# A change to a kernel

A Trainium2 kernel in Tile for eight cores. Each change is traced through the code before it is run; then its result is given, and at the end why.

## The inputs

From the reference program:

~~~python
D_MODEL = 1024
BATCH = 1
SEQ = 1024
DEPTH = 1
GRID_W = 64
CTX_LEN = 256
N_MIXERS = 2
M_HEADS = 4
M_DV = D_MODEL // M_HEADS
M_DK = M_DV // 2
M_CHUNK = 128
M_PROJ = 2 * M_HEADS * M_DK + 2 * M_HEADS * M_DV + 4 * M_HEADS
F_GROUPS = 8
F_GROUP_DIM = D_MODEL // F_GROUPS
FFN_DIM = 2816
CONV_W = 3
EPS = 1e-6
kernel_name = "hybrid_mlstm_fourier_dit_block"
_drawn_inputs = setup_float32
def setup_float32(seed: int = 0) -> dict:
    key = jax.random.key(0)
    ks = jax.random.split(key, 24)
    D, F = D_MODEL, FFN_DIM
    NA = (DEPTH + N_MIXERS - 1) // N_MIXERS
    NB = DEPTH // N_MIXERS
    nrm = jax.random.normal
    x = nrm(ks[0], (BATCH, SEQ, D), jnp.float32)
    c = nrm(ks[1], (BATCH, D), jnp.float32)
    ctx = nrm(ks[2], (BATCH, CTX_LEN, D), jnp.float32)
    c_ctx = nrm(ks[3], (D,), jnp.float32)
    ada_w = nrm(ks[4], (DEPTH, D, 6 * D), jnp.float32) * D ** -0.5
    ada_b = 0.02 * nrm(ks[5], (DEPTH, 6 * D), jnp.float32)
    pre_mix_g = 1.0 + 0.05 * nrm(ks[6], (DEPTH, D), jnp.float32)
    post_mix_g = 1.0 + 0.05 * nrm(ks[7], (DEPTH, D), jnp.float32)
    pre_ffn_g = 1.0 + 0.05 * nrm(ks[8], (DEPTH, D), jnp.float32)
    post_ffn_g = 1.0 + 0.05 * nrm(ks[9], (DEPTH, D), jnp.float32)
    ffn_up_w = nrm(ks[10], (DEPTH, D, 2 * F), jnp.float32) * D ** -0.5
    ffn_conv_w = nrm(ks[11], (DEPTH, CONV_W, F), jnp.float32) * CONV_W ** -0.5
    ffn_conv_b = 0.02 * nrm(ks[12], (DEPTH, F), jnp.float32)
    ffn_down_w = nrm(ks[13], (DEPTH, F, D), jnp.float32) * F ** -0.5
    m_in_w = nrm(ks[14], (NA, D, M_PROJ), jnp.float32) * D ** -0.5
    lin_b = 0.02 * nrm(ks[15], (NA, M_PROJ - 4 * M_HEADS), jnp.float32)
    f_base = jnp.linspace(3.0, 6.0, M_HEADS, dtype=jnp.float32)
    gn = 0.1 * nrm(ks[16], (NA, 4, M_HEADS), jnp.float32)
    gate_b = gn + jnp.stack([jnp.zeros_like(f_base), f_base, jnp.zeros_like(f_base), f_base])[None]
    m_in_b = jnp.concatenate([lin_b, gate_b.reshape(NA, 4 * M_HEADS)], axis=-1)
    m_norm_g = 1.0 + 0.05 * nrm(ks[17], (NA, M_HEADS * M_DV), jnp.float32)
    m_out_w = nrm(ks[18], (NA, M_HEADS * M_DV, D), jnp.float32) * (M_HEADS * M_DV) ** -0.5
    f_out_w = nrm(ks[19], (NB, D, D), jnp.float32) * D ** -0.5
    f_out_b = 0.02 * nrm(ks[20], (NB, D), jnp.float32)
    return {"x": x, "c": c, "ctx": ctx, "c_ctx": c_ctx,
            "ada_w": ada_w, "ada_b": ada_b,
            "pre_mix_g": pre_mix_g, "post_mix_g": post_mix_g,
            "pre_ffn_g": pre_ffn_g, "post_ffn_g": post_ffn_g,
            "ffn_up_w": ffn_up_w, "ffn_conv_w": ffn_conv_w, "ffn_conv_b": ffn_conv_b,
            "ffn_down_w": ffn_down_w,
            "m_in_w": m_in_w, "m_in_b": m_in_b, "m_norm_g": m_norm_g, "m_out_w": m_out_w,
            "f_out_w": f_out_w, "f_out_b": f_out_b}
def setup_float32(seed=0):
    import zlib
    import numpy as np
    out = dict(_drawn_inputs(seed))
    spreads = {}
    factors = {'ffn_conv_b': 7.751}
    for name, (base, spread) in spreads.items():
        noise = np.random.default_rng([zlib.crc32(name.encode()), seed]).standard_normal(out[name].shape)
        drawn = base * np.exp(spread * noise) if base else spread * noise
        out[name] = __import__('jax').numpy.asarray(drawn.astype(out[name].dtype))
    for name, factor in factors.items():
        out[name] = (out[name] * factor).astype(out[name].dtype)
    return out
def setup_inputs():
    return {k: jnp.asarray(v).astype(jnp.bfloat16) for k, v in setup_float32(0).items()}
~~~

## The kernel

This version passes the check below.

~~~python
import concourse.bass as bass
from concourse import libnrt, mybir
AX = ("core_a", "core_b", "hbm")
BF = mybir.dt.bfloat16
F32 = mybir.dt.float32
ACT = mybir.ActivationFunctionType
ALU = mybir.AluOpType
AXX = mybir.AxisListType.X
EPS = 1e-6
NEG = -1e30
def input_shard_spec():
    return {
        "c": (None, AX),
        "c_ctx": (AX,),
        "ada_w": (None, AX, None),
    }
def kernel(tc, ins, outs):
    nc = tc.nc
    out = outs[0]
    class Ordered:
        def __init__(self, engine):
            self.engine = engine
        def __getattr__(self, name):
            call = getattr(self.engine, name)
            def run(*args, **kw):
                done = call(*args, **kw)
                if hasattr(done, "ins"):
                    tc.keep_in_program_order(done)
                return done
            return run
    V, S, G, T, Y = (Ordered(e) for e in (nc.vector, nc.scalar, nc.gpsimd, nc.tensor, nc.sync))
    ds = bass.ds
    x, ctx = ins["x"], ins["ctx"]
    w_in, b_in = ins["m_in_w"], ins["m_in_b"]
    with tc.sbuf_pool(name="sb", bufs=1) as sb, tc.sbuf_pool(name="wk", bufs=4) as wk, tc.psum_pool(
        name="ps", bufs=6
    ) as psp, tc.psum_pool(name="pacc", bufs=1) as pacc:
        def ps(shape, dtype=F32):
            return psp.tile(shape, dtype, name="ps", tag="ps")
        def st(shape, dtype, name, tag=None):
            return sb.tile(shape, dtype, name=name, tag=tag or name)
        sync_dep = mybir.DependencyInfo(mybir.DependencyClass.Sync, mybir.DependencyReason.DATA)
        def after(ins_, first):
            tc.add_manual_dep(ins_.ins, first.ins.name, sync_dep, reason="hold")
            return ins_
        c2 = st([128, 2], BF, "c2")
        S.dma_start(out=c2[:, 0:1], in_=ins["c"][0].unsqueeze(1))
        S.dma_start(out=c2[:, 1:2], in_=ins["c_ctx"][:].unsqueeze(1))
        adaw = st([128, 6144], BF, "adaw")
        Y.dma_start(out=adaw[:, 0:2048], in_=ins["ada_w"][0, :, 0:2048])
        def rows(ap):
            return ap.rearrange("(a b) -> a b", b=128)
        vr = st([56, 128], BF, "vr")
        S.dma_start(out=vr[0:48, :], in_=rows(ins["ada_b"][0]))
        S.dma_start(out=vr[48:56, :], in_=rows(ins["pre_mix_g"][0]))
        S.preload_act_table_set("natural_log_exp_and_others")
        idf = st([128, 128], F32, "idf")
        G.memset(idf[:], 1.0)
        G.affine_select(out=idf[:], in_=idf[:], compare_op=ALU.is_equal, fill=0.0, base=0, pattern=[[-1, 128]], channel_multiplier=1)
        idb = st([128, 128], BF, "idb")
        G.tensor_copy(idb[:], idf[:])
        nidb = st([128, 128], BF, "nidb")
        onesf = st([128, 128], F32, "onesf")
        V.memset(onesf[:], 1.0)
        onesb = st([1, 128], BF, "onesb")
        V.memset(onesb[:], 1.0)
        mhalf = st([128, 6], F32, "mhalf")
        G.memset(mhalf[:], -0.5)
        stk = st([128, 3, 128], F32, "stk")
        V.memset(stk[:], 1.0)
        for a in range(3):
            sgn = 1 if a != 1 else -1
            G.affine_select(out=stk[:, a, :], in_=stk[:, a, :], compare_op=ALU.is_ge, fill=0.0, base=0, pattern=[[sgn, 128]], channel_multiplier=-sgn)
        G.tensor_scalar_mul(nidb[:], idf[:], -1.0)
        pid = nc.partition_id()
        hd = pid // 2
        par = pid % 2
        partner = hd * 2 + par * (-1) + 1
        xx = [st([128, 2, 2, 1024], BF, f"xx{n}", tag=f"w{n}") for n in range(3)]
        xt = [xx[i // 2][:, 0, i % 2] for i in range(6)]
        xs = [xx[i // 2][:, 1, i % 2] for i in range(6)]
        for i in range(4):
            Y.dma_start(
                out=xt[2 + i], in_=x[0, ds(128 * i + par * (512 + 128 * (3 - 2 * i)), 128), :]
            )
        for i in range(2):
            Y.dma_start(out=xt[i], in_=ctx[0, ds(128 * i + par * (128 * (1 - 2 * i)), 128), :])
        vr1 = st([28, 128], BF, "vr1")
        vr2 = st([88, 128], BF, "vr2")
        w3 = w_in[0].rearrange("(k p) n -> p k n", p=128)
        gw16 = st([128, 8, 16], BF, "gw16")
        wkk = st([128, 8, 128], BF, "wkk")
        wq = st([128, 8, 128], BF, "wq")
        wv = st([128, 8, 260], BF, "wv")
        wo = st([128, 8, 256], BF, "wo")
        Y.dma_start(out=gw16[:], in_=w3[:, :, 3072:3088])
        for h in range(2):
            Y.dma_start(out=wv[:, 4 * h : 4 * h + 4, 0:256], in_=w3[:, 4 * h : 4 * h + 4, ds(hd * 256 + 1024, 256)])
        brow = st([1, 516], BF, "brow")
        b16 = st([1, 16], BF, "b16")
        Y.dma_start(out=b16[:], in_=b_in[0:1, 3072:3088])
        Y.dma_start(out=brow[:, 0:256], in_=b_in[0:1, ds(hd * 256 + 1024, 256)])
        Y.dma_start(out=brow[:, 260:516], in_=b_in[0:1, ds(hd * 256 + 2048, 256)])
        Y.dma_start(out=vr1[26:27, :], in_=b_in[0:1, ds(hd * 128, 128)])
        Y.dma_start(out=vr1[27:28, :], in_=b_in[0:1, ds(hd * 128 + 512, 128)])
        for row, name in [(0, "pre_ffn_g"), (8, "post_mix_g"), (16, "post_ffn_g")]:
            Y.dma_start(out=vr1[row : row + 8, :], in_=rows(ins[name][0]))
        Y.dma_start(out=vr1[24:26, :], in_=rows(ins["m_norm_g"][0, ds(hd * 256, 256)]))
        tri = st([128, 2, 128], F32, "tri")
        msk = st([128, 2, 128], BF, "msk")
        G.tensor_copy(tri[:], stk[:, ds(par, 2), :])
        G.tensor_scalar(out=msk[:], in0=tri[:], scalar1=-1.0, scalar2=-NEG, op0=ALU.add, op1=ALU.mult)
        vv = st([128, 6, 257], BF, "vv")
        V.memset(vv[:, :, 256:257], 1.0)
        ex = st([128, 12], F32, "ex")
        V.memset(ex[:], 0.0)
        rm = st([128, 12], F32, "rm")
        V.memset(rm[:, 0:1], 0.0)
        V.memset(rm[:, 7:8], NEG)
        sq = st([128, 4, 3], F32, "sq")
        V.memset(sq[:], 0.0)
        def rsq(o, i, scale):
            G.tensor_scalar(out=o, in0=i, scalar1=scale, scalar2=EPS, op0=ALU.mult, op1=ALU.add)
            G.tensor_tensor(o, o, mhalf[:, 0 : o.shape[1]], op=ALU.pow)
        epsc = st([128, 1], F32, "epsc")
        V.memset(epsc[:], EPS)
        def rsa(o, i, scale):
            S.activation(o, i, ACT.Ln, scale=scale, bias=epsc[:])
            return S.activation(o, o, ACT.Exp, scale=-0.5)
        wout = [st([128, 4, 1024], BF, f"wout{i}", tag=f"w{9 + i}") for i in range(2)]
        xr = st([128, 1024], BF, "xr")
        u3 = ins["ffn_up_w"][0].rearrange("(k p) n -> p k n", p=128)
        d3 = ins["ffn_down_w"][0].rearrange("(f p) n -> p f n", p=128)
        pieces = [("u", q) for q in range(6)] + [("d", 0)]
        for g in (3, 4):
            pieces += [("u", 2 * g), ("u", 2 * g + 1), ("d", g - 2)]
        pieces += [("u", 10), ("d", 3), ("d", 4), ("d", 5)]
        slots = [f"w{i}" for i in (0, 1, 2, 3, 4, 5, 6, 7, 8, 9, 10, 0, 1, 2, 3, 4, 5)]
        fw = {}
        def load(n, gate=None):
            kind, q = pieces[n]
            t = st([128, 4096], BF, f"fw{n}", tag=slots[n])
            if kind == "u":
                v = t[:].rearrange("p (a k n) -> p a k n", a=2, k=8)
                d = [Y.dma_start(out=v[:, a], in_=u3[:, :, a * 2816 + q * 256 : a * 2816 + q * 256 + 256]) for a in range(2)]
            else:
                v = t[:].rearrange("p (f n) -> p f n", n=1024)
                d = [
                    Y.dma_start(out=v[:, 2 * h : 2 * h + 2], in_=d3[:, 4 * q + 2 * h : 4 * q + 2 * h + 2, :])
                    for h in range(2 if q < 5 else 1)
                ]
            if gate is not None:
                for i in d:
                    after(i, gate)
            fw[(kind, q)] = v
        adas = st([128, 96], F32, "adas")
        adr1 = st([128, 8, 32], F32, "adr1")
        adr2 = st([128, 8, 64], F32, "adr2")
        mx = st([128, 2], F32, "mx")
        mall = st([128, 8, 2], F32, "mall")
        stx = st([128, 258], BF, "stx")
        stall = st([128, 8, 258], BF, "stall")
        yT = st([128, 2, 512], BF, "yT")
        yall = st([128, 2, 8, 64], BF, "yall")
        V.memset(stx[:, 257:258], 0.0)
        fin = [st([128, 512], BF, f"fin{h}") for h in range(2)]
        fa = [st([128, 8, 512], BF, f"fa{h}") for h in range(2)]
        with tc.collective(
            replica_groups=[list(range(8))],
            shared_outs=[adr1[:], adr2[:], mall[:], stall[:], yall[:], fa[0][:], fa[1][:]],
            sems=7,
        ) as cc:
            sems = list(cc.sems)
            def bcast(o, i, **kw):
                s = sems.pop(0)
                inc = cc.remote_dma_broadcast_einops(o, i, remote_sem=s, **kw)
                tc.keep_in_program_order(cc.last_trigger)
                cc.wait_inc(s, inc, acquire=[o])
            ce = st([128, 2], F32, "ce")
            S.activation(ce[:], c2[:], ACT.Exp, scale=-1.0)
            V.tensor_scalar_add(ce[:], ce[:], 1.0)
            V.reciprocal(ce[:], ce[:])
            csil = st([128, 2], BF, "csil")
            V.tensor_tensor(csil[:], c2[:], ce[:], op=ALU.mult)
            pv = pacc.tile([128, 56], BF, name="pv", tag="acc0")
            T.transpose(pv[:], vr[:], idb[0:56, 0:56])
            vt = st([128, 84], F32, "vt")
            S.copy(vt[:, 0:56], pv[:])
            pa = ps([128, 32])
            for ct in range(16):
                T.matmul(pa[:, 2 * ct : 2 * ct + 2], lhsT=adaw[:, ct * 128 : (ct + 1) * 128], rhs=csil[:], start=True, stop=True)
            b16v = b16[:].rearrange("p (g h) -> p g h", h=4)
            G.tensor_copy(brow[:, 256:258].unsqueeze(2), b16v[:, ds(par * 2, 2), ds(hd, 1)])
            G.tensor_copy(brow[:, 258:260].unsqueeze(2), b16v[:, ds(par * (-2) + 2, 2), ds(hd, 1)])
            ad1 = V.tensor_copy(adas[:, 0:32], pa[:, 0:32])
            bcast(adr1[:], adas[:, 0:32], repeat="R p f -> S p R f")
            def held(**kw):
                after(Y.dma_start(**kw), ad1)
            held(out=wq[:], in_=w3[:, :, ds(hd * 128, 128)])
            held(out=wkk[:], in_=w3[:, :, ds(hd * 128 + 512, 128)])
            held(out=wo[:], in_=w3[:, :, ds(hd * 256 + 2048, 256)])
            held(out=vr2[0:66, :], in_=ins["ffn_conv_w"][0].rearrange("j (a b) -> (j a) b", b=128))
            held(out=vr2[66:88, :], in_=rows(ins["ffn_conv_b"][0]))
            wo3 = ins["m_out_w"][0].rearrange("(k p) n -> p k n", p=128)
            for i in range(2):
                held(out=wout[i][:], in_=wo3[:, 4 * i : 4 * i + 4, :])
            held(out=adaw[:, 2048:6144], in_=ins["ada_w"][0, :, 2048:6144])
            held(out=xr[0:64, :], in_=x[0, ds(pid * 64, 64), :])
            held(out=xr[64:128, :], in_=x[0, ds(hd * (-128) + par * 64 + 896, 64), :])
            for n in range(3):
                load(n, ad1)
            bb = st([128, 260], F32, "bb")
            def warm(n, rhs):
                p = ps([128, 512])
                for _ in range(n):
                    T.matmul(p[:, 0 : rhs.shape[1]], lhsT=idb[:], rhs=rhs, start=True, stop=True)
            warm(24, nidb[:])
            ss = st([128, 6], F32, "ss")
            rs = st([128, 6], F32, "rs")
            junk = st([128, 1024], BF, "junk")
            junk2 = st([128, 1024], BF, "junk2")
            def square(i, act):
                if act:
                    S.activation(junk[:], xt[i], ACT.Square, accum_out=ss[:, i : i + 1])
                else:
                    V.scalar_tensor_tensor(junk2[:], in0=xt[i], scalar=1.0, in1=xt[i], op0=ALU.mult, op1=ALU.mult, accum_out=ss[:, i : i + 1])
            dg = st([128, 6, 128], BF, "dg")
            def diags(lo):
                for i in (lo, lo + 1):
                    V.tensor_scalar_mul(dg[:, i, :], idb[:], rs[:, i : i + 1])
            def turn(o, i, k):
                T.matmul(o, lhsT=xt[i][:, k * 128 : (k + 1) * 128], rhs=dg[:, i, :], start=True, stop=True)
            def affine(o, i, a, b, act):
                if act:
                    return S.activation(o, i, ACT.Identity, scale=a, bias=b)
                else:
                    return V.tensor_scalar(out=o, in0=i, scalar1=a, scalar2=b, op0=ALU.mult, op1=ALU.add)
            hxT = st([128, 8, 768], BF, "hxT")
            mod = st([128, 48, 2], F32, "mod")
            B1 = st([128, 8, 2], F32, "B1")
            ng = st([128, 2], F32, "ng")
            A1 = st([128, 8, 2], F32, "A1")
            square(2, True)
            square(3, False)
            square(4, True)
            rsa(rs[:, 2:4], ss[:, 2:4], 1.0 / 1024)
            square(5, False)
            rsa(rs[:, 4:6], ss[:, 4:6], 1.0 / 1024)
            diags(2)
            diags(4)
            kk = (0, 2, 1, 3, 4, 6, 5, 7)
            ptx = {k: ps([128, 512]) for k in kk[:6]}
            for k in kk[6:]:
                ptx[k] = pacc.tile([128, 512], F32, name="ptx", tag=f"acc{kk.index(k) % 2}")
            for i in range(4):
                for k in kk:
                    turn(ptx[k][:, i * 128 : (i + 1) * 128], 2 + i, k)
            V.tensor_reduce(out=mod[:, 0:16, :].rearrange("p a b -> p (a b)"), in_=adr1[:].rearrange("p r f -> p f r"), axis=AXX, op=ALU.add)
            for j in range(2):
                V.tensor_tensor(A1[:, :, j], mod[:, 8:16, j], vt[:, 8:16], op=ALU.add)
                V.scalar_tensor_tensor(A1[:, :, j], in0=A1[:, :, j], scalar=1.0, in1=vt[:, 48:56], op0=ALU.add, op1=ALU.mult)
                V.tensor_tensor(B1[:, :, j], mod[:, 0:8, j], vt[:, 0:8], op=ALU.add)
            for k in kk:
                affine(hxT[:, k, 256:768], ptx[k][:], A1[:, k, 0:1], B1[:, k, 0:1], k // 2 % 2)
            square(0, True)
            square(1, False)
            rsa(rs[:, 0:2], ss[:, 0:2], 1.0 / 1024)
            diags(0)
            gwv = gw16[:].rearrange("p k (g h) -> p k g h", h=4)
            G.tensor_copy(wv[:, :, 256:258].unsqueeze(3), gwv[:, :, ds(par * 2, 2), ds(hd, 1)])
            G.tensor_copy(wv[:, :, 258:260].unsqueeze(3), gwv[:, :, ds(par * (-2) + 2, 2), ds(hd, 1)])
            lz = st([128, 2, 10], F32, "lz")
            li, z = lz[:, 0], lz[:, 1]
            def vmm(p, i, k):
                T.matmul(p[:], lhsT=hxT[:, k, i * 128 : (i + 1) * 128], rhs=wv[:, k, :], start=(k == 0), stop=(k == 7))
            def vevac(p, i):
                V.tensor_tensor(lz[:, :, i], p[:, 256:258], bb[:, 256:258], op=ALU.add)
                if i >= 2:
                    V.tensor_tensor(lz[:, :, 11 - i], p[:, 258:260], bb[:, 258:260], op=ALU.add)
                V.tensor_tensor(vv[:, i, 0:256], p[:, 0:256], bb[:, 0:256], op=ALU.add)
            p0, p1 = ps([128, 260]), ps([128, 260])
            for k in kk:
                vmm(p0, 2, k)
                vmm(p1, 3, k)
            ptc = [pacc.tile([128, 2, 256], F32, name="ptc", tag=f"acc{i}") for i in range(2)] + [ps([128, 2, 256]) for i in range(2)]
            for i in range(2):
                for k in range(8):
                    turn(ptc[k // 2][:, k % 2, i * 128 : (i + 1) * 128], i, k)
            pb = ps([128, 260])
            T.matmul(pb[:], lhsT=onesb[:], rhs=brow[:, 0:260], start=True, stop=True)
            S.copy(bb[:], pb[:])
            pv1 = ps([128, 28], BF)
            T.transpose(pv1[:], vr1[:], idb[0:28, 0:28])
            for k in (0, 4, 1, 5, 2, 6, 3, 7):
                affine(hxT[:, k, 0:256], ptc[k // 2][:, k % 2, :], A1[:, k, 1:2], B1[:, k, 1:2], k // 4)
            vevac(p0, 2)
            vevac(p1, 3)
            V.tensor_copy(vt[:, 56:84], pv1[:])
            V.tensor_scalar_mul(ng[:], vt[:, 80:82], 0.5)
            for i in (4, 5, 0, 1):
                p0 = ps([128, 260])
                for k in range(8):
                    vmm(p0, i, k)
                vevac(p0, i)
            qT = st([128, 512], BF, "qT")
            kT = st([128, 768], BF, "kT")
            sg = st([128, 4, 256], F32, "sg")
            def oproj(j):
                p = ps([128, 256])
                T.matmul(p[:], lhsT=onesb[:], rhs=brow[:, 260:516], start=True, stop=False)
                for k in range(8):
                    T.matmul(p[:], lhsT=hxT[:, k, 256 + j * 128 : 384 + j * 128], rhs=wo[:, k, :], start=False, stop=(k == 7))
                return S.activation(sg[:, j, :], p[:], ACT.Tanh, scale=0.5)
            lf = st([128, 10], F32, "lf")
            V.scalar_tensor_tensor(lf[:], in0=z, scalar=-1.0, in1=z, op0=ALU.mult, op1=ALU.max)
            S.activation(lf[:], lf[:], ACT.Exp, scale=-1.0)
            ln = S.activation(lf[:], lf[:], ACT.Ln, bias=1.0)
            S.preload_act_table_set("exp_and_others")
            V.scalar_tensor_tensor(lf[:], in0=z, scalar=0.0, in1=lf[:], op0=ALU.min, op1=ALU.subtract)
            V.tensor_tensor_scan(ex[:, 1:7], onesf[:, 0:6], lf[:, 0:6], 0.0, ALU.mult, ALU.add)
            V.tensor_tensor_scan(ex[:, 8:12], onesf[:, 0:4], lf[:, 6:10], 0.0, ALU.mult, ALU.add)
            pq = ps([128, 512])
            for k in range(8):
                T.matmul(pq[:], lhsT=wq[:, k, :], rhs=hxT[:, k, 256:768], start=(k == 0), stop=(k == 7))
            V.tensor_scalar(out=qT[:], in0=pq[:], scalar1=vt[:, 82:83], scalar2=128.0 ** -0.5, op0=ALU.add, op1=ALU.mult)
            pg = ps([128, 11])
            T.matmul(pg[:, 0:6], lhsT=tri[:, 0, :], rhs=lf[:, 0:6], start=True, stop=False)
            T.matmul(pg[:, 0:6], lhsT=onesf[:], rhs=ex[:, 0:6], start=False, stop=True)
            T.matmul(pg[:, 6:10], lhsT=tri[:, 1, :], rhs=lf[:, 6:10], start=True, stop=False)
            T.matmul(pg[:, 6:10], lhsT=onesf[:], rhs=ex[:, 7:11], start=False, stop=True)
            T.matmul(pg[:, 10:11], lhsT=onesf[:], rhs=ex[:, 6:7], start=True, stop=True)
            Gs = st([128, 11], F32, "Gs")
            V.tensor_copy(Gs[:], pg[:])
            a10 = st([128, 10], F32, "a10")
            V.tensor_tensor(a10[:], li, Gs[:, 0:10], op=ALU.subtract)
            ab = st([128, 10], BF, "ab")
            V.tensor_copy(ab[:], a10[:])
            abf = st([128, 10], F32, "abf")
            V.tensor_copy(abf[:], ab[:])
            pk = ps([128, 512])
            for k in range(8):
                T.matmul(pk[:], lhsT=wkk[:, k, :], rhs=hxT[:, k, 256:768], start=(k == 0), stop=(k == 7))
            S.activation(kT[:, 256:768], pk[:], ACT.Identity, bias=vt[:, 83:84])
            pt = ps([10, 128])
            T.transpose(pt[:], abf[:], idf[:])
            tm = st([10, 1], F32, "tm")
            V.tensor_reduce(out=tm[:], in_=pt[:], axis=AXX, op=ALU.max)
            dm = st([128, 8], F32, "dm")
            def diag(d):
                pd = ps([128, 4, 128])
                for j in range(4):
                    col = 2 + j if d == 0 else 6 + j
                    T.matmul(pd[:, j, :], lhsT=ab[:, col : col + 1].to_broadcast([128, 128]), rhs=idb[:], start=True, stop=False)
                    T.matmul(pd[:, j, :], lhsT=idb[:], rhs=msk[:, 1 - d, :], start=False, stop=True)
                V.tensor_reduce(out=dm[:, 4 * d : 4 * d + 4], in_=pd[:], axis=AXX, op=ALU.max)
            diag(0)
            diag(1)
            pkc = ps([128, 256])
            for k in range(8):
                T.matmul(pkc[:], lhsT=wkk[:, k, :], rhs=hxT[:, k, 0:256], start=(k == 0), stop=(k == 7))
            S.activation(kT[:, 0:256], pkc[:], ACT.Identity, bias=vt[:, 83:84])
            pm = ps([128, 10])
            T.matmul(pm[:], lhsT=tm[:].to_broadcast([10, 128]), rhs=idf[0:10, 0:10], start=True, stop=True)
            oproj(3)
            oproj(2)
            tms = st([128, 10], F32, "tms")
            V.tensor_copy(tms[:], pm[:])
            V.tensor_tensor_scan(rm[:, 1:7], tms[:, 0:6], tms[:, 0:6], 0.0, ALU.max, ALU.max)
            V.tensor_tensor_scan(rm[:, 8:12], tms[:, 6:10], tms[:, 6:10], NEG, ALU.max, ALU.max)
            V.tensor_tensor(mx[:, 0:1], Gs[:, 10:11], rm[:, 6:7], op=ALU.add)
            V.tensor_copy(mx[:, 1:2], mx[:, 0:1])
            bcast(mall[:], mx[:], repeat="R p f -> S p R f")
            nMe = st([128, 1], F32, "nMe")
            V.tensor_scalar_mul(nMe[:], rm[:, 6:7], -1.0)
            ws = st([128, 6], F32, "ws")
            S.activation(ws[:], a10[:, 0:6], ACT.Exp, bias=nMe[:])
            M = st([128, 8], F32, "M")
            Mb = st([128, 8], BF, "Mb")
            V.tensor_tensor(M[:, 0:4], dm[:, 0:4], rm[:, 2:6], op=ALU.max)
            V.tensor_copy(Mb[:, 0:4], M[:, 0:4])
            V.tensor_tensor(M[:, 4:8], dm[:, 4:8], rm[:, 7:11], op=ALU.max)
            mv = st([128, 32], F32, "mv")
            A2 = st([128, 8], F32, "A2")
            pgc = st([128, 2, 8], BF, "pgc")
            pgb = st([128, 2, 1024], BF, "pgb")
            vt2 = st([128, 88], F32, "vt2")
            def ada_cols():
                V.tensor_reduce(out=mod[:, 16:48, :].rearrange("p a b -> p (a b)"), in_=adr2[:].rearrange("p r f -> p f r"), axis=AXX, op=ALU.add)
                V.tensor_tensor(mv[:], mod[:, 16:48, 0], vt[:, 16:48], op=ALU.add)
                V.scalar_tensor_tensor(A2[:], in0=mv[:, 16:24], scalar=1.0, in1=vt[:, 56:64], op0=ALU.add, op1=ALU.mult)
                V.tensor_tensor(pgc[:, 0, :], mv[:, 0:8], vt[:, 64:72], op=ALU.mult)
                V.tensor_tensor(pgc[:, 1, :], mv[:, 24:32], vt[:, 72:80], op=ALU.mult)
            def ada_rows(a):
                for hf in range(2):
                    p = ps([128, 4, 128])
                    for k in range(4):
                        kx = hf * 4 + k
                        T.matmul(p[:, k, :], lhsT=pgc[:, a, kx : kx + 1].to_broadcast([128, 128]), rhs=idb[:], start=True, stop=True)
                    S.copy(pgb[:, a, hf * 512 : (hf + 1) * 512], p[:].rearrange("p a b -> p (a b)"))
            Pn = [fa[0][:, i, :] for i in range(6)]
            Pf = [fa[1][:, i, :] for i in range(4)]
            def brow_mm(p, j, col, d, masked):
                T.matmul(p[:, j * 128 : (j + 1) * 128], lhsT=Mb[:, col : col + 1].to_broadcast([128, 128]), rhs=nidb[:], start=True, stop=not masked)
                if masked:
                    T.matmul(p[:, j * 128 : (j + 1) * 128], lhsT=idb[:], rhs=msk[:, d, :], start=False, stop=True)
            def score(i):
                pS = ps([128, 512])
                T.matmul(pS[:], lhsT=kT[:, i * 128 : (i + 1) * 128], rhs=qT[:], start=True, stop=True)
                return pS
            def near(i, pS, p):
                lo = max(0, i - 2) * 128
                E = wk.tile([128, 512], F32, name="E", tag="E")
                S.activation(E[:, lo:], p[:, lo:], ACT.Exp, bias=a10[:, i : i + 1])
                V.tensor_tensor(Pn[i][:, lo:], pS[:, lo:], E[:, lo:], op=ALU.mult)
            pbc = ps([128, 512])
            for j in range(4):
                brow_mm(pbc, j, j, 0, False)
            near(0, score(0), pbc)
            near(1, score(1), pbc)
            pkk = pacc.tile([128, 6, 128], BF, name="pkk", tag="acc0")
            for i in range(6):
                T.transpose(pkk[:, i, :], kT[:, i * 128 : (i + 1) * 128], idb[:])
            kw = st([128, 6, 128], BF, "kw")
            for i in range(6):
                V.tensor_scalar_mul(kw[:, i, :], pkk[:, i, :], ws[:, i : i + 1])
            def state():
                pc = pacc.tile([128, 257], F32, name="pc", tag="acc1")
                for i in range(6):
                    T.matmul(pc[:], lhsT=kw[:, i, :], rhs=vv[:, i, :], start=(i == 0), stop=(i == 5))
                sx = V.tensor_copy(stx[:, 0:257], pc[:])
                bcast(stall[:], stx[:], repeat="R p f -> S p R f")
                for n in range(3, 7):
                    load(n, sx)
            min_ = st([128, 2], F32, "min_")
            G.tensor_copy(min_[:], mall[:, ds(partner, 1), :].squeeze(1))
            G.tensor_scalar(out=Mb[:, 4:8], in0=M[:, 4:8], scalar1=min_[:, 0:1], scalar2=None, op0=ALU.max)
            mt = st([128, 8], F32, "mt")
            fl = st([128, 8], F32, "fl")
            for o in range(4):
                pS = score(2 + o)
                p = ps([128, 512])
                for j in range(o, 4):
                    brow_mm(p, j, j, 0, j == o)
                near(2 + o, pS, p)
                if o == 0:
                    state()
                p = ps([128, 512])
                for j in range(o + 1):
                    brow_mm(p, j, 7 - j, 1, j == o)
                hi = (o + 1) * 128
                E = wk.tile([128, 512], F32, name="E", tag="E")
                S.activation(E[:, :hi], p[:, :hi], ACT.Exp, bias=a10[:, 9 - o : 10 - o])
                V.tensor_tensor(Pf[o][:, :hi], pS[:, :hi], E[:, :hi], op=ALU.mult)
                if o == 1:
                    V.tensor_tensor(mt[:], Gs[:, 2:10], Mb[:], op=ALU.add)
                    S.activation(fl[:], mt[:], ACT.Exp, scale=-1.0)
            p = ps([128, 512])
            for j in range(4):
                brow_mm(p, j, 7 - j, 1, False)
            E = wk.tile([128, 512], F32, name="E", tag="E")
            S.activation(E[:], p[:], ACT.Exp, bias=min_[:, 0:1])
            qb = st([128, 512], BF, "qb")
            V.tensor_tensor(qb[:], qT[:], E[:], op=ALU.mult)
            t1 = fa[1][:, 4:8, :].bitcast(F32)
            hs = st([128, 4, 256], F32, "hs", tag="wv")
            hg = st([128, 4, 256], BF, "hg", tag="wq")
            hj = st([128, 256], BF, "hj")
            hss = st([128, 4], F32, "hss")
            hr = st([128, 4], F32, "hr")
            rn = st([128, 8], F32, "rn")
            yb = st([128, 4, 256], BF, "yb")
            Cin = st([128, 258], BF, "Cin")
            pns = []
            def absmax(r, f):
                V.scalar_tensor_tensor(r, in0=r, scalar=-1.0, in1=r, op0=ALU.mult, op1=ALU.max)
                V.tensor_tensor(r, r, f, op=ALU.max)
                V.reciprocal(r, r)
            G.tensor_copy(Cin[:], stall[:, ds(partner, 1), :].squeeze(1))
            for j in range(4):
                p = ps([128, 257])
                for i in range(3 + j):
                    T.matmul(p[:], lhsT=Pn[i][:, j * 128 : (j + 1) * 128], rhs=vv[:, i, :], start=(i == 0), stop=(i == 2 + j))
                V.tensor_copy(rn[:, j : j + 1], p[:, 256:257])
                pns.append(p)
            absmax(rn[:, 0:4], fl[:, 0:4])
            for j in range(4):
                S.activation(t1[:, j, :], pns[j][:, 0:256], ACT.Copy, scale=rn[:, j : j + 1])
            pfs = [pacc.tile([128, 257], F32, name="pf", tag=f"acc{i}") for i in range(2)] + [ps([128, 257]) for _ in range(2)]
            js = (3, 2, 1, 0)
            for n, j in enumerate(js):
                p = pfs[n]
                for i in range(j, 4):
                    T.matmul(p[:], lhsT=Pf[i][:, j * 128 : (j + 1) * 128], rhs=vv[:, 2 + i, :], start=(i == j), stop=False)
            for n, j in enumerate(js):
                T.matmul(pfs[n][:], lhsT=qb[:, j * 128 : (j + 1) * 128], rhs=Cin[:, 0:257], start=False, stop=True)
            for n in range(4):
                V.tensor_copy(rn[:, 4 + n : 5 + n], pfs[n][:, 256:257])
            absmax(rn[:, 4:8], fl[:, 4:8])
            for b in range(2):
                for n in (2 * b, 2 * b + 1):
                    j = js[n]
                    V.scalar_tensor_tensor(hs[:, n, :], in0=pfs[n][:, 0:256], scalar=rn[:, 4 + n : 5 + n], in1=t1[:, j, :], op0=ALU.mult, op1=ALU.add)
                    S.activation(hj[:], hs[:, n, :], ACT.Square, accum_out=hss[:, n : n + 1])
                rsq(hr[:, 2 * b : 2 * b + 2], hss[:, 2 * b : 2 * b + 2], 1.0 / 256)
                if b == 0:
                    oproj(1)
                    oproj(0)
            for n, j in enumerate(js):
                V.scalar_tensor_tensor(hg[:, n, :], in0=sg[:, j, :], scalar=1.0, in1=hs[:, n, :], op0=ALU.add, op1=ALU.mult)
            pa2 = ps([128, 64])
            for ct in range(32):
                T.matmul(pa2[:, 2 * ct : 2 * ct + 2], lhsT=adaw[:, (16 + ct) * 128 : (17 + ct) * 128], rhs=csil[:], start=True, stop=True)
            S.copy(adas[:, 32:96], pa2[:])
            bcast(adr2[:], adas[:, 32:96], repeat="R p f -> S p R f")
            py = [ps([128, 512], BF) for _ in range(2)]
            for n, j in enumerate(js):
                if n % 2:
                    S.activation(yb[:, j, :], hg[:, n, :], ACT.Copy, scale=hr[:, n : n + 1])
                else:
                    V.tensor_scalar_mul(yb[:, j, :], hg[:, n, :], hr[:, n : n + 1])
                for ct in range(2):
                    T.transpose(py[ct][:, j * 128 : (j + 1) * 128], yb[:, j, ct * 128 : (ct + 1) * 128], idb[:])
            yi = V.tensor_scalar_mul(yT[:, 0, :], py[0][:], ng[:, 0:1])
            ya = S.activation(yT[:, 1, :], py[1][:], ACT.Copy, scale=ng[:, 1:2])
            bcast(yall[:], yT[:], rearrange="R p c (S t) -> S p c R t")
            S.activation(junk[:], xr[:], ACT.Square, accum_out=sq[:, 3, 0:1])
            S.preload_act_table_set("natural_log_exp_and_others")
            for n in range(7, 9):
                load(n, yi)
            warm(8, yT[:, 0, :])
            ada_cols()
            ada_rows(0)
            u = st([128, 1024], F32, "u", tag="hxT")
            x1 = st([128, 1024], F32, "x1", tag="sg")
            cuts = (slice(0, 512), slice(512, 896), slice(896, 1024))
            for c, sl in enumerate(cuts):
                w = sl.stop - sl.start
                p = ps([128, w])
                n = 0
                for hh in range(4):
                    for ct in range(2):
                        T.matmul(p[:], lhsT=yall[:, ct, 2 * hh : 2 * hh + 2, :].rearrange("p r t -> p (r t)"), rhs=wout[hh // 2][:, (2 * hh + ct) % 4, sl], start=(n == 0), stop=(n == 7))
                        n += 1
                S.activation(junk[:, sl], p[:], ACT.Square, accum_out=sq[:, 0, c : c + 1])
                V.tensor_tensor(u[:, sl], p[:], pgb[:, 0, sl], op=ALU.mult)
                V.scalar_tensor_tensor(junk2[:, sl], in0=u[:, sl], scalar=2.0, in1=xr[:, sl], op0=ALU.mult, op1=ALU.mult, accum_out=sq[:, 2, c : c + 1])
                if c == 0:
                    S.activation(junk[:, sl], u[:, sl], ACT.Square, accum_out=sq[:, 1, c : c + 1])
            S.activation(junk[:, cuts[1]], u[:, cuts[1]], ACT.Square, accum_out=sq[:, 1, 1:2])
            V.scalar_tensor_tensor(junk2[:, cuts[2]], in0=u[:, cuts[2]], scalar=1.0, in1=u[:, cuts[2]], op0=ALU.mult, op1=ALU.mult, accum_out=sq[:, 1, 2:3])
            for n in range(9, 17):
                load(n)
            warm(6, yT[:, 1, :])
            pg2 = []
            for hf in range(2):
                p = ps([128, 4, 128])
                for k in range(4):
                    kx = hf * 4 + k
                    T.matmul(p[:, k, :], lhsT=pgc[:, 1, kx : kx + 1].to_broadcast([128, 128]), rhs=idb[:], start=True, stop=True)
                pg2.append(p)
            pvt = ps([128, 88], BF)
            T.transpose(pvt[:], vr2[:], idb[0:88, 0:88])
            warm(8, yT[:, 1, :])
            sm = st([128, 4], F32, "sm")
            V.tensor_reduce(out=sm[:], in_=sq[:], axis=AXX, op=ALU.add)
            r1 = st([128, 1], F32, "r1")
            rsa(r1[:], sm[:, 0:1], 1.0 / 1024)
            r2 = st([128, 1], F32, "r2")
            G.tensor_scalar(out=r2[:], in0=sm[:, 1:2], scalar1=r1[:], scalar2=sm[:, 2:3], op0=ALU.mult, op1=ALU.add)
            G.tensor_scalar(out=r2[:], in0=r2[:], scalar1=r1[:], scalar2=sm[:, 3:4], op0=ALU.mult, op1=ALU.add)
            G.tensor_scalar_max(r2[:], r2[:], 0.0)
            rsa(r2[:], r2[:], 1.0 / 1024)
            for hf in range(2):
                sl = slice(hf * 512, (hf + 1) * 512)
                V.scalar_tensor_tensor(x1[:, sl], in0=u[:, sl], scalar=r1[:], in1=xr[:, sl], op0=ALU.mult, op1=ALU.add)
            xn = st([128, 1024], BF, "xn", tag="junk2")
            hx2T = st([128, 8, 128], BF, "hx2T")
            for hf in range(2):
                sl = slice(hf * 512, (hf + 1) * 512)
                ph = ps([128, 4, 128], BF)
                if hf == 0:
                    V.tensor_scalar_mul(xn[:, sl], x1[:, sl], r2[:])
                else:
                    S.activation(xn[:, sl], x1[:, sl], ACT.Copy, scale=r2[:])
                for k in range(4):
                    T.transpose(ph[:, k, :], xn[:, (4 * hf + k) * 128 : (4 * hf + k + 1) * 128], idb[:])
                for k in range(4):
                    kx = 4 * hf + k
                    af = affine(hx2T[:, kx, :], ph[:, k, :], A2[:, kx : kx + 1], mv[:, 8 + kx : 9 + kx], hf)
            S.preload_act_table_set("silu_and_others")
            for hf in range(2):
                S.copy(pgb[:, 1, hf * 512 : (hf + 1) * 512], pg2[hf][:].rearrange("p a b -> p (a b)"))
            S.copy(vt2[:], pvt[:])
            actT = st([128, 22, 128], BF, "actT")
            acc = [pacc.tile([128, 512], F32, name="acc", tag=f"acc{i}") for i in range(2)]
            def up(g):
                nf_ = 4 if g < 5 else 2
                pg_ = ps([128, 4, 2, 64])
                pu = ps([128, 4, 128])
                for f in range(nf_):
                    w = fw[("u", (4 * g + f) // 2)]
                    fs = slice((f % 2) * 128, (f % 2) * 128 + 128)
                    for a, o in ((1, pg_[:, f].rearrange("p r t -> p (r t)")), (0, pu[:, f])):
                        for k in range(8):
                            T.matmul(o, lhsT=w[:, a, k, fs], rhs=hx2T[:, k, :], start=(k == 0), stop=(k == 7))
                tg = wk.tile([128, 4, 2, 64], F32, name="tg", tag="E")
                for f in range(nf_):
                    ft = 4 * g + f
                    S.activation(tg[:, f], pg_[:, f], ACT.Identity, scale=vt2[:, 22 + ft : 23 + ft], bias=vt2[:, 66 + ft : 67 + ft])
                for f in range(nf_):
                    ft = 4 * g + f
                    V.scalar_tensor_tensor(tg[:, f, :, 1:64], in0=pg_[:, f, :, 0:63], scalar=vt2[:, ft : ft + 1], in1=tg[:, f, :, 1:64], op0=ALU.mult, op1=ALU.add)
                    V.scalar_tensor_tensor(tg[:, f, :, 0:63], in0=pg_[:, f, :, 1:64], scalar=vt2[:, 44 + ft : 45 + ft], in1=tg[:, f, :, 0:63], op0=ALU.mult, op1=ALU.add)
                sv = wk.tile([128, 4, 128], F32, name="sv", tag="E")
                S.activation(sv[:, 0:nf_], tg[:, 0:nf_].rearrange("p f r t -> p f (r t)"), ACT.Silu)
                V.tensor_tensor(actT[:, 4 * g : 4 * g + nf_, :], sv[:, 0:nf_], pu[:, 0:nf_], op=ALU.mult)
            def down(g):
                for f in range(4 if g < 5 else 2):
                    ft = 4 * g + f
                    for hf in range(2):
                        T.matmul(acc[hf][:], lhsT=actT[:, ft, :], rhs=fw[("d", g)][:, f, hf * 512 : (hf + 1) * 512], start=(ft == 0), stop=(ft == 21))
            up(0)
            up(1)
            for g in range(2, 6):
                up(g)
                down(g - 2)
            down(4)
            down(5)
            sq3 = st([128, 2], F32, "sq3")
            r3 = st([128, 1], F32, "r3")
            u2 = st([128, 1024], F32, "u2", tag="hxT")
            for hf in range(2):
                sl = slice(hf * 512, (hf + 1) * 512)
                S.activation(junk[:, sl], acc[hf][:], ACT.Square, accum_out=sq3[:, hf : hf + 1])
                V.tensor_tensor(u2[:, sl], acc[hf][:], pgb[:, 1, sl], op=ALU.mult)
            V.tensor_tensor(r3[:], sq3[:, 0:1], sq3[:, 1:2], op=ALU.add)
            rsq(r3[:], r3[:], 1.0 / 1024)
            for hf in range(2):
                sl = slice(hf * 512, (hf + 1) * 512)
                V.scalar_tensor_tensor(fin[hf][:], in0=u2[:, sl], scalar=r3[:], in1=x1[:, sl], op0=ALU.mult, op1=ALU.add)
            phys = libnrt.logical_to_physical_core_id
            mask = libnrt.get_dma_mask_from_physical
            for arm in tc.SwitchCoreId([mybir.EngineType.Pool, mybir.EngineType.SP], n=128):
                rank = arm.logical % 8
                base = arm.logical - rank
                dst = phys(base)
                to = libnrt.PhysicalAddress.from_phys(dst)
                for hf in range(2):
                    cc.remote_dma(
                        fa[hf][:, rank, :],
                        fin[hf][:],
                        remote_sem=sems[hf],
                        pid=to.pnc,
                        routing_id=to.rid,
                        dma_engine_mask=mask(arm.pa.phys, dst),
                    )
                if rank == 0:
                    total = sum(bin(mask(phys(base + r), dst)).count("1") for r in range(8))
                    for hf in range(2):
                        sl = slice(hf * 512, (hf + 1) * 512)
                        cc.wait_inc(sems[hf], total, acquire=[fa[hf][:]])
                        nc.sync.dma_start(out=out[0, 0:512, sl].rearrange("(r t) n -> t r n", t=64), in_=fa[hf][0:64])
                        for i in range(4):
                            lo = 896 - 128 * i
                            nc.sync.dma_start(out=out[0, lo : lo + 128, sl].rearrange("(r t) n -> t r n", t=64), in_=fa[hf][64:128, 2 * i : 2 * i + 2, :])
~~~

## The check

Each version is built for the chip and then run in the instruction-level simulator with its race detector on. The run must end, and the outputs must be finite and agree with the reference within bounds. A version can fail by a data race, a semaphore race, a deadlock, NaN or inf, wrong values, a read of memory that it has not written, or a refusal by the build. The simulator fills memory that was never written with NaN and refuses most reads of bytes that still belong to an earlier tile. Tile gives a tile its slot at its first write; tiles of one tag take their slots in the order in which the code first writes them, while other ready work may be reordered; a deadlock over slots is found when the kernel is built.

## Change 1, to the kernel above

~~~diff
--- before.py
+++ after.py
@@ -190,8 +190,6 @@
             for ct in range(16):
                 T.matmul(pa[:, 2 * ct : 2 * ct + 2], lhsT=adaw[:, ct * 128 : (ct + 1) * 128], rhs=csil[:], start=True, stop=True)
             b16v = b16[:].rearrange("p (g h) -> p g h", h=4)
-            G.tensor_copy(brow[:, 256:258].unsqueeze(2), b16v[:, ds(par * 2, 2), ds(hd, 1)])
-            G.tensor_copy(brow[:, 258:260].unsqueeze(2), b16v[:, ds(par * (-2) + 2, 2), ds(hd, 1)])
             ad1 = V.tensor_copy(adas[:, 0:32], pa[:, 0:32])
             bcast(adr1[:], adas[:, 0:32], repeat="R p f -> S p R f")
             def held(**kw):
@@ -242,30 +240,36 @@
             A1 = st([128, 8, 2], F32, "A1")
             square(2, True)
             square(3, False)
+            rsa(rs[:, 2:4], ss[:, 2:4], 1.0 / 1024)
             square(4, True)
-            rsa(rs[:, 2:4], ss[:, 2:4], 1.0 / 1024)
+            V.tensor_reduce(out=mod[:, 0:16, :].rearrange("p a b -> p (a b)"), in_=adr1[:].rearrange("p r f -> p f r"), axis=AXX, op=ALU.add)
             square(5, False)
             rsa(rs[:, 4:6], ss[:, 4:6], 1.0 / 1024)
             diags(2)
-            diags(4)
-            kk = (0, 2, 1, 3, 4, 6, 5, 7)
+            kk = (0, 1, 2, 5, 3, 6, 4, 7)
             ptx = {k: ps([128, 512]) for k in kk[:6]}
             for k in kk[6:]:
                 ptx[k] = pacc.tile([128, 512], F32, name="ptx", tag=f"acc{kk.index(k) % 2}")
-            for i in range(4):
+            for i in range(2):
                 for k in kk:
                     turn(ptx[k][:, i * 128 : (i + 1) * 128], 2 + i, k)
-            V.tensor_reduce(out=mod[:, 0:16, :].rearrange("p a b -> p (a b)"), in_=adr1[:].rearrange("p r f -> p f r"), axis=AXX, op=ALU.add)
             for j in range(2):
                 V.tensor_tensor(A1[:, :, j], mod[:, 8:16, j], vt[:, 8:16], op=ALU.add)
                 V.scalar_tensor_tensor(A1[:, :, j], in0=A1[:, :, j], scalar=1.0, in1=vt[:, 48:56], op0=ALU.add, op1=ALU.mult)
                 V.tensor_tensor(B1[:, :, j], mod[:, 0:8, j], vt[:, 0:8], op=ALU.add)
+            diags(4)
             for k in kk:
-                affine(hxT[:, k, 256:768], ptx[k][:], A1[:, k, 0:1], B1[:, k, 0:1], k // 2 % 2)
+                for i in range(2, 4):
+                    turn(ptx[k][:, i * 128 : (i + 1) * 128], 2 + i, k)
             square(0, True)
-            square(1, False)
+            square(1, True)
             rsa(rs[:, 0:2], ss[:, 0:2], 1.0 / 1024)
-            diags(0)
+            for k in kk:
+                affine(hxT[:, k, 256:768], ptx[k][:], A1[:, k, 0:1], B1[:, k, 0:1], k > 4)
+                if k == 3:
+                    diags(0)
+            G.tensor_copy(brow[:, 256:258].unsqueeze(2), b16v[:, ds(par * 2, 2), ds(hd, 1)])
+            G.tensor_copy(brow[:, 258:260].unsqueeze(2), b16v[:, ds(par * (-2) + 2, 2), ds(hd, 1)])
             gwv = gw16[:].rearrange("p k (g h) -> p k g h", h=4)
             G.tensor_copy(wv[:, :, 256:258].unsqueeze(3), gwv[:, :, ds(par * 2, 2), ds(hd, 1)])
             G.tensor_copy(wv[:, :, 258:260].unsqueeze(3), gwv[:, :, ds(par * (-2) + 2, 2), ds(hd, 1)])
@@ -283,25 +287,26 @@
                 vmm(p0, 2, k)
                 vmm(p1, 3, k)
             ptc = [pacc.tile([128, 2, 256], F32, name="ptc", tag=f"acc{i}") for i in range(2)] + [ps([128, 2, 256]) for i in range(2)]
-            for i in range(2):
-                for k in range(8):
+            for k in range(8):
+                for i in range(2):
                     turn(ptc[k // 2][:, k % 2, i * 128 : (i + 1) * 128], i, k)
             pb = ps([128, 260])
             T.matmul(pb[:], lhsT=onesb[:], rhs=brow[:, 0:260], start=True, stop=True)
             S.copy(bb[:], pb[:])
-            pv1 = ps([128, 28], BF)
-            T.transpose(pv1[:], vr1[:], idb[0:28, 0:28])
-            for k in (0, 4, 1, 5, 2, 6, 3, 7):
-                affine(hxT[:, k, 0:256], ptc[k // 2][:, k % 2, :], A1[:, k, 1:2], B1[:, k, 1:2], k // 4)
-            vevac(p0, 2)
-            vevac(p1, 3)
-            V.tensor_copy(vt[:, 56:84], pv1[:])
-            V.tensor_scalar_mul(ng[:], vt[:, 80:82], 0.5)
+            for n, k in enumerate((0, 2, 1, 3, 4, 6, 5, 7)):
+                affine(hxT[:, k, 0:256], ptc[k // 2][:, k % 2, :], A1[:, k, 1:2], B1[:, k, 1:2], k // 2 % 2)
+                if n == 3:
+                    vevac(p0, 2)
+                    vevac(p1, 3)
             for i in (4, 5, 0, 1):
                 p0 = ps([128, 260])
                 for k in range(8):
                     vmm(p0, i, k)
                 vevac(p0, i)
+            pv1 = ps([128, 28], BF)
+            T.transpose(pv1[:], vr1[:], idb[0:28, 0:28])
+            V.tensor_copy(vt[:, 56:84], pv1[:])
+            V.tensor_scalar_mul(ng[:], vt[:, 80:82], 0.5)
             qT = st([128, 512], BF, "qT")
             kT = st([128, 768], BF, "kT")
             sg = st([128, 4, 256], F32, "sg")
~~~

### Trace

1. The hunks in order.
 - Hunk 1 takes two G copies into `brow[:, 256:260]` out of the place before `ad1`.
 - Hunk 2a: `rsa(rs[:, 2:4])` moves ahead of `square(4)`, and the `adr1` reduction into `mod` moves ahead of `square(5)`.
 - Hunk 2b: `kk` becomes (0,1,2,5,3,6,4,7). The main turns split into i=0,1 and i=2,3, and `diags(4)` falls after A1/B1 on V.
 - Hunk 2c: `square(1)` goes to ACT. The main affines use `k > 4`, with `diags(0)` inside their loop. The `brow` copies return after it.
 - Hunk 3: the context turns run k-outer, the context affines get a new order and engine split, and `vevac` of p0/p1 moves inside. `pv1`, `vt[:, 56:84]` and `ng` move below the four value projections.

2. `brow`. Who writes columns 256:260 before a read? The first reader is `T.matmul(pb[:], lhsT=onesb[:], rhs=brow[:, 0:260]...)`, in hunk 3. The G copies now stand before the `wv` gate copies, hence before `pb` in trace order, so the read depends on them. The DMAs into `brow` cover 0:256 and 260:516, disjoint from 256:260. `b16v` is still defined above and views `b16`, which has its own tag. GpSimd touches SBUF only here. No wait leaves with the removal except the one on the `b16` DMA, which moves along with the copies.

3. Early reduction. V now runs square(3), then the reduction of `adr1`, then square(5). Could V wait on something that V itself must produce later? The broadcast sends `adas[:, 0:32]`, written by `ad1 = V.tensor_copy(...)`, earlier on V. The data of every core's send depends only on its own `ad1`, `pa`, `csil` and `adaw`. The `wait_inc` with `acquire=[o]` is inside `bcast`, ahead of the reduction. The write of `mod[:, 0:16, :]` needs nothing else, and `mod` is declared above. So V stalls until the peers send, and no peer needs V's later work to send.

4. ACT order there: square(2), Ln/Exp on `rs[:, 2:4]`, square(4), Ln/Exp on `rs[:, 4:6]`. The first Ln reads `ss[:, 3]` from V's square(3), which stands before the reduction. The second reads `ss[:, 5]` from square(5), which follows the reduction. V's `diags(2)` then waits on `rs[:, 2:4]`, already available. ACT waits on V and V on ACT, but each time on an earlier item, so no cycle forms.

5. Main turns.
 - The first half uses `dg[:, 2]` and `dg[:, 3]`, written by `diags(2)`: for i=0, `xt[2]` and columns 0:128; for i=1, `xt[3]` and columns 128:256.
 - The second half, i=2 and 3, uses `dg[:, 4]` and `dg[:, 5]` from `diags(4)`, which now follows A1/B1 but precedes these turns.
 - Columns 256:512 are filled, so each [128,512] bank is whole before its affine.
 - Every turn is a single `start=True, stop=True` matmul. The Trainium skill's PSUM page says that `first_mm` clears bits and not data, so an earlier block of columns keeps its values.

6. PSUM slots for `ptx`. With bufs=6 the ps tiles in first-write order are `pa`, the warm tile, then k = 0,1,2,5,3,6. `pa` is released after `ad1`, and the warm tile after its last matmul, since nobody reads it. Dictionary order equals turn order `kk`, so first writes match. k=4 has `kk.index` 6 and takes acc0; k=7 has 7 and takes acc1. acc0's earlier user `pv` is already copied to `vt`. All eight banks are filled with no wait on an affine.

7. Main affines. k=0,1,2,3,4 run on V; 5,6,7 on ACT. All eight of `hxT[:, k, 256:768]` are written. ACT first does square(0), square(1) and the Ln/Exp on `rs[:, 0:2]`; none needs PSUM. V does 0,1,2,3, then `diags(0)` (which needs those ACT results), then 4. ACT's affines need A1/B1 and turns only. The `k == 3` test is met once, at the fifth trip, so `diags(0)` runs exactly once. Both squares on ACT write `junk` in queue order, and `ss[:, 0]` and `ss[:, 1]` are separate accumulators.

8. Does the `kk` order suit the accumulation in `vmm`? It uses `start=(k == 0), stop=(k == 7)`, and `kk` begins with 0 and ends with 7. p0 and p1 are separate tiles and hence separate banks, so interleaving them does not clear each other's bits.

9. Slots after that. p0, p1, ptc[2], ptc[3] and `pb` ask for five ps slots; ptx 0,1,2,5,3,6 are all read by affines earlier in order, so all six free up. ptc[0] takes acc0 after the affine of k=4, and ptc[1] takes acc1 after that of k=7. Under the k-outer loop first writes run ptc[0], [1], [2], [3], then `pb`. Projection i=4 takes the sixth slot; i=5 needs the release of the old p0.

10. Could `vevac(p0, 2)` wait on something behind projection i=5? V's order is context affines k=0 and k=1, then the two `vevac`s, then k=4,5. ACT's is the `bb` copy, then 2,3,6,7. At n==3, k=3 has been passed and `vevac` reads `bb`, which ACT copied from `pb` before its affines. `pb` follows the context turns on T, which need `dg[:, 0:2]` and slots freed by the main affines. So of T's work the evacuation depends only on what stands before i=4. Python's `p0` is still the old tile at n==3, since the rebinding is in the later loop. Projection 0 reads `hxT[:, k, 0:128]` after all eight context affines.

11. Bank sharing in `ptc`. Each bank holds two values of k: bank 0 goes to V (k=0,1), bank 1 to ACT, bank 2 to V, bank 3 to ACT, since `k // 2 % 2` follows the bank. No bank is read by both engines. With k outer, the k=0 block is complete while T may still write k=1 in the same bank. The Trainium skill's PSUM page makes any TensorE write against an engine read in one bank and quadrant an error. The tracker for same-bank pairs of two engines within a tensor serializes these, and the turns are traced first, so the overlap closes.

12. Late `pv1`. Readers of `vt[:, 56:84]` are `ng`, `vt[:, 82:83]` in qT, `vt[:, 83:84]` in kT and the later `ada_cols`; all stand below the new place. A1/B1 read only columns 0:56. `pv1` needs a ps slot after the projections, and `vevac`s on V ahead of its copy free them. `idb` and `vr1` do not change.

13. Weighing. No access lost its writer, no slot wait points forward, and arithmetic is only reordered or moved between ACT and V. The riskiest new access is `vevac(p0, 2)` inside the context affine loop, closed by `S.copy(bb[:], pb[:])` standing before ACT's context affines and by `pb` having a free slot. The forecast is a pass.

Verdict before the run: it passes the check (chance of passing: 91 in 100).

### Result

The version passed the check.

## Why change 1 passed

A near version read memory that it had not written, or went out of bounds:

~~~text
concourse.bass_interp.WorkerFailure: Worker process crashed during simulation: 1 (exit code 1), 2 (exit code 1), 3 (exit code 1), 4 (exit code 1), 5 (exit code 1), 6 (exit code 1), 7 (exit code 1), 8 (exit code 1)
Worker 1 raised RuntimeError: Attempt to read data for sbuf tensor dg_284 (id: 62) accessed memory that's uninitialized
(The other workers' errors are in this exception's `raised`, and on stderr.)
~~~

From that version to this one:

~~~diff
--- before.py
+++ after.py
@@ -251,5 +251,5 @@
             for k in kk[6:]:
                 ptx[k] = pacc.tile([128, 512], F32, name="ptx", tag=f"acc{kk.index(k) % 2}")
-            for i in range(4):
+            for i in range(2):
                 for k in kk:
                     turn(ptx[k][:, i * 128 : (i + 1) * 128], 2 + i, k)
@@ -259,4 +259,7 @@
                 V.tensor_tensor(B1[:, :, j], mod[:, 0:8, j], vt[:, 0:8], op=ALU.add)
             diags(4)
+            for k in kk:
+                for i in range(2, 4):
+                    turn(ptx[k][:, i * 128 : (i + 1) * 128], 2 + i, k)
             square(0, True)
             square(1, True)
~~~

The easiest place to break is `dg`, because the change lets `diags(4)` fall from just after `diags(2)` to after the A1/B1 arithmetic. `turn` uses `rhs=dg[:, i, :]`, so the turns of `xt[4]` and `xt[5]` need `dg[:, 4]` and `dg[:, 5]`, and only `V.tensor_scalar_mul(dg[:, i, :], ...)` in `diags(4)` writes those.

Tile makes a read wait for a write only if the code issues that write before it. Here `for i in range(2):` limits the first turns to `dg[:, 2]` and `dg[:, 3]`, and the loop `for i in range(2, 4):` stands after `diags(4)`, so each read has an earlier writer to wait for.

The near version kept `for i in range(4):` ahead of `diags(4)`. It stopped with "sbuf tensor dg_284 ... accessed memory that's uninitialized", the message that such a read gives. The message names the tensor and not the slice; the slice is `dg[:, 4]` or `dg[:, 5]`, since the two versions differ only in those turns and every other turn has its `diags` call earlier in the code. In the earlier passing kernel `diags(4)` directly after `diags(2)` protected the same `range(4)` loop.

The deciding rule comes from the code order and the message. What the near version would compute on a chip is not run.

The trace in hindsight. The forecast was right. Step 5 decided it: "`diags(4)`, which now follows A1/B1 but precedes these turns" is the order that the near version broke. Step 9 rested on a guess in "i=5 needs the release of the old p0": slots come from a free pool, and `pb`, read by `S.copy(bb[:], pb[:])`, may free one first; the pass needs neither. Step 13 ranked `vevac(p0, 2)` as riskiest, while the run that failed stopped on `dg`. The pass settles, for the simulator, the doubts over the early `adr1` reduction, the slots and the late `pv1`.

To carry over. When a change moves one producer of a sliced buffer later and splits the loop that consumes it, list for every trip which slice it reads and check that the call writing that slice stands earlier in the code.
